# A change to a kernel

A Trainium2 kernel in Tile. Each change is traced through the code before it is run; then its result is given, and at the end why.

## The inputs

From the reference program:

~~~python
D_MODEL = 2048
BATCH = 1
SEQ = 512
DEPTH = 1
PLE_DIM = 256
MIX_WIDTH = D_MODEL
LRU_WIDTH = MIX_WIDTH // 2
LRU_BLOCKS = 16
LRU_BLOCK_DIM = LRU_WIDTH // LRU_BLOCKS
CONV_WIDTH = 4
LRU_C = 8.0
HEAD_DIM = 64
N_HEADS = (MIX_WIDTH - LRU_WIDTH) // HEAD_DIM
N_KV = 4
HEADS_PER_KV = N_HEADS // N_KV
KV_W = N_KV * HEAD_DIM
CMP_LEN = 32
CMP_STRIDE = 16
CMP_HIDDEN = 256
SEL_BLOCK = 64
N_SELECT = 16
N_LOCAL_FORCED = 2
WINDOW = 512
Q_BLOCK = 128
SEL_Q_CHUNK = 32
N_BUCKETS = 32
MAX_DISTANCE = 128
D_FF = 4 * D_MODEL
NORM_EPS = 1e-6
NEG_INF = -1e30
FORCE_SCORE = 1e4
IN_SIZES = (LRU_WIDTH, LRU_WIDTH, N_HEADS * HEAD_DIM, KV_W, KV_W, KV_W, KV_W, KV_W, KV_W, 3 * N_HEADS)
IN_DIM = sum(IN_SIZES)
SPLIT_POINTS = tuple(int(v) for v in np.cumsum(IN_SIZES)[:-1])
kernel_name = "hymba_rglru_nsa_hybrid_layer"
~~~

The reference program's inputs, by name, type and shape:

~~~text
x: float32 [1, 512, 2048]
p: float32 [1, 1, 512, 256]
norm_mix_pre: float32 [1, 2048]
norm_mix_post: float32 [1, 2048]
norm_mlp_pre: float32 [1, 2048]
norm_mlp_post: float32 [1, 2048]
w_in: float32 [1, 2048, 4656]
conv_w: float32 [1, 4, 1024]
conv_b: float32 [1, 1024]
lru_wa: float32 [1, 16, 64, 64]
lru_ba: float32 [1, 16, 64]
lru_wx: float32 [1, 16, 64, 64]
lru_bx: float32 [1, 16, 64]
lru_lambda: float32 [1, 1024]
cmp_pe_k: float32 [1, 32, 64]
cmp_w1_k: float32 [1, 2048, 256]
cmp_w2_k: float32 [1, 256, 64]
cmp_pe_v: float32 [1, 32, 64]
cmp_w1_v: float32 [1, 2048, 256]
cmp_w2_v: float32 [1, 256, 64]
rel_bias: float32 [32, 16]
gnorm_lru: float32 [1, 1024]
gnorm_nsa: float32 [1, 1024]
w_out: float32 [1, 2048, 2048]
mlp_w1: float32 [1, 2048, 8192]
mlp_w2: float32 [1, 8192, 2048]
ple_gate: float32 [1, 2048, 2048]
ple_proj: float32 [1, 256, 2048]
~~~

## The kernel

This version passes the check below. Parts that the changes do not touch are left out, as marked.

~~~python
import math
from contextlib import ExitStack
import numpy as np
import concourse.bass as bass
import concourse.tile as tile
from concourse import mybir
F32 = mybir.dt.float32
F32R = mybir.dt.float32r
AF = mybir.ActivationFunctionType
ALU = mybir.AluOpType
AX = mybir.AxisListType
P = 128
S = 512
D = 2048
KT = D // P
DFF = 8192
LW = 1024
NH = 16
NG = 4
R = 4
HD = 64
NB = 4
NCMP = 31
# ... lines 24 to 28 left out
FW = 10
F0, F1, F2 = -11.75, -48, -3
NTAB = 1039
H = S // 2
PRIO = 20000
SL = 0.7
RMT = 11.5
WO = (-12, -11, -10, -9, -7, -5)
NPL = 6
# ... lines 38 to 61 stand in the diff
QL = 1.0
HA = (-5, 6.5, 7, 12, 17.5, 18.5)
HSC = (0, 2, 4, 4)
# ... lines 65 to 76 left out
GP = (7,)
# ... lines 78 to 83 left out
RO1 = 0.5
HO = 2.75
RF0 = 1.75
# ... lines 87 to 140 stand in the diff
ORDER = (1, 2, 6, 7, 5, 4, 3)
NAME = {1: "11", 2: "12", 6: "s2", 7: "21", 5: "s1", 3: "s2", 4: "22"}
GC1 = 0.7978845608028654 * 0.044715
GC0 = 0.7978845608028654
V_MIXPRE, V_MIXPOST, V_MLPPRE, V_MLPPOST = 0, 16, 32, 48
V_GLRU, V_GNSA, V_CW, V_CB, V_BA, V_BX, V_LAM = 64, 72, 80, 112, 120, 128, 136
V_N = 144
RIGHT = "right"
def f32(ap):
    return ap.bitcast(F32)
def rev(ap):
    dims = [list(d) for d in ap.ap]
    step, n = dims[-1]
    dims[-1] = [-step, n]
    return bass.AP(tensor=ap.tensor, offset=ap.offset + step * (n - 1), ap=dims)
class Strip:
    def __init__(self, src, mm, lo=None):
        self.src, self.mm, self.lo = src, mm, lo
class Build:
    def __init__(self, tc, ctx, A, out):
        self.tc, self.nc, self.ctx, self.A, self.out = tc, tc.nc, ctx, A, out
        self.T, self.hooks, self.strips, self.wait, self.hl, self.cur = {}, {}, [], [], {}, []
        self.now = None
    def pool(self, name, bufs=1, side=None, space=None, ctx=None):
        kw = {"reuse_waits": "tile"}
        if side is not None:
            kw["side"] = side
        if space is not None:
            kw["space"] = space
        if space == bass.MemoryType.DRAM:
            del kw["reuse_waits"]
        return (ctx or self.ctx).enter_context(self.tc.tile_pool(name=name, bufs=bufs, **kw))
    def split(self, hi, lo, src, gain=None, eng=None):
        nc = self.nc
        if gain is None:
            nc.scalar.activation(hi, src, AF.Copy)
            (eng or nc.vector).tensor_tensor(lo, src, f32(hi), op=ALU.subtract)
        else:
            nc.scalar.activation(hi, src, AF.Copy, scale=gain)
            nc.vector.scalar_tensor_tensor(lo, src, gain, f32(hi), op0=ALU.mult, op1=ALU.subtract)
    def mm3(self, ps, whi, wlo, ahi, alo, start, stop):
        mm = self.nc.tensor.matmul
        mm(ps, whi, ahi, start=start, stop=False)
        mm(ps, whi, alo, start=False, stop=False)
        mm(ps, wlo, ahi, start=False, stop=stop)
    def at(self, j, fn, *a):
        key = math.floor(4 * j + 0.5)
        assert self.now is None or key > self.now, (key, self.now)
        self.hooks.setdefault(key, []).append((fn, a))
    def fire(self, key):
        self.now = key
        for fn, a in self.hooks.pop(key, []):
            fn(*a)
    def flush(self):
        for w in self.wait:
            w[1](*w[2:])
        self.wait = []
    def go(self):
        n = len(self.strips)
        j = min(self.hooks) // 4
        while j < n or self.wait or self.hooks:
# ... lines 202 to 209 left out
            for _ in range(2):
                if self.wait and self.wait[0][0] in self.T:
                    w = self.wait.pop(0)
# ... lines 213 to 220 left out
    def raw_tile(self):
        return self.wp.tile([P, 1024], F32, tag="raw", name="raw", bufs=5)
    def sum_tile(self, name="wsum"):
        return self.wp.tile([P, 1024], F32, tag="wsum", name=name, bufs=3)
    def bank(self, tag="mm"):
        ring, n = self.rings[tag]
        self.rings[tag][1] += 1
        b = ring[n % len(ring)]
        return self.ps.tile([P, S], F32, tag=f"b{b}", name="ps_" + tag, bufs=1)
# ... lines 230 to 232 left out
    def unit(self, shape=(P, 2, 2, H)):
        n = self.T["un"]
        self.T["un"] = n + 1
        return self.unit_y(shape) if n % 24 < 10 else self.unit_x(shape)
    def unit_x(self, shape=(P, 2, 2, H)):
        return self.T["cx"].tile(list(shape), F32R, tag="cx", name="cx", bufs=14)
    def unit_y(self, shape=(P, 2, 2, H)):
        return self.T["cy"].tile(list(shape), F32R, tag="cy", name="cy", bufs=10)
    def z_tile(self, name="z"):
        return self.T["zp"].tile([P, 2, S], F32, tag="z", name=name, bufs=self.T["zb"])
    def add_plain(self, base, src, acts, evict, cond, offs=(-7, -6, -5, -4)):
        q, st = {}, {}
        n = len(src)
        def load(i, c):
            q[i, c] = self.z_tile("zw").rearrange("p a n -> p (a n)") if n == 2 and c and cond == "Rm" else self.raw_tile()
            self.nc.sync.dma_start(q[i, c], src[i][:, c * 1024:(c + 1) * 1024])
        def mms(j, i, s, k):
            if i not in st:
                st[i] = self.bank()
            hi, lo = self.hl[j]
# ... lines 253 to 255 left out
        def mm(i, s):
            def f(j, k):
                if s == 0:
                    if i == 0:
                        for x in range(n):
                            mms(j + x, x, 0, k)
                else:
                    mms(j, i, s, k)
                if s == 3 and k == 3:
                    self.wait.append((cond, evict, i, st[i], st))
            return f
        for c, oo in enumerate((offs, (-3, 1, 2, 3) if n == 4 else (-5, -4))):
            for i in range(n):
                self.at(base + oo[i], load, i, c)
# ... lines 270 to 284 stand in the diff
            t = self.sum_tile()
            q["s1"] = t[:, :n]
            if n == 512:
# ... lines 288 to 297 left out
    def add_pair(self, n, q, units, sink, last=False, lo=lambda p: None, extra=()):
        st = {}
        extra = list(extra)
        nk = n // 512
        def mm(p, s):
            def f(j, k):
                if s == 0 and k == 0:
                    if not self.cur:
                        self.cur = [self.bank().rearrange("p (a n) -> p a n", a=2)]
                    self.cur.append(("sn", sink, p, self.cur[0][:, len(self.cur) - 1, :], st))
                hi, lo = self.hl[j]
                u = units[p][2 * s + k // 2]
                self.mm3(self.cur[-1][3], hi[:, k * P:(k + 1) * P], lo[:, k * P:(k + 1) * P], u[:, k % 2, 0, :],
                         u[:, k % 2, 1, :], s + k == 0, s == nk - 1 and k == 3)
                if s == nk - 1 and k == 3 and (len(self.cur) == 3 or last and p == ORDER[-1]):
                    self.wait += self.cur[1:]
                    self.cur = []
            return f
# ... lines 316 to 323 left out
    def pair_a(self, b, src, m, units, sink, last=False, first=False, offs=None, lo=lambda p: None, extra=()):
        q = {}
        for nm, o in zip(("11", "12", "21", "22"), offs or PA):
            self.at(b + (o // 2 if first else o), self.load_a, q, src, m, nm)
        for o, which in zip(WSA, (1, 2, 3)):
# ... lines 329 to 341 stand in the diff
            T["zctx"].close()
        T["zctx"], T["zb"] = ExitStack(), zb
        T["zp"] = self.pool("z", side=RIGHT, ctx=T["zctx"])
    def open_sn(self, ctx):
        self.T["sn"] = self.pool("sn", side=RIGHT, ctx=ctx)
    def snap(self, st, nm):
        st[nm] = self.T["sn"].tile([P, H], F32, tag="sn" + nm, name="sn" + nm, bufs=1)
        return st[nm]
    def z_evict(self, p, ps, st, z=None):
# ... lines 351 to 353 left out
        z1, z2 = st["z"][:, 0, :], st["z"][:, 1, :]
# ... lines 355 to 359 left out
            v.tensor_tensor(self.snap(st, "u2"), ps, st["p1"], op=ALU.add)
# ... lines 361 to 370 left out
    def square_sum(self, m, y, sq):
# ... lines 372 to 379 left out
    def add_square(self, p, out, a, b, sq, rows):
        for r, c in self.done(p):
            self.nc.vector.tensor_tensor(out[:, r, c], a[:, r, c], b[:, r, c], op=ALU.add)
            self.nc.scalar.activation(sq[:, r, c], out[:, r, c], AF.Square)
        if p == ORDER[-1]:
# ... lines 385 to 396 stand in the diff
        if i == 1:
            nc.gpsimd.tensor_tensor(y11, y12, y11, op=ALU.subtract)
        elif i == 2:
            nc.vector.tensor_tensor(t2, y22, y11, op=ALU.subtract)
        elif i == 3:
            nc.gpsimd.tensor_tensor(y12, y22, y12, op=ALU.subtract)
        else:
            nc.vector.tensor_tensor(y21, y21, t2, op=ALU.subtract)
    def combo_split(self, p, Y, t2, u, eng=None):
        y11, y12, y21, y22 = Y[0][:, :, :H], Y[0][:, :, H:], Y[1][:, :, :H], Y[1][:, :, H:]
        src = {1: y11, 2: y21, 6: t2, 7: y12, 5: y11, 3: y22, 4: y21}[p]
        self.split(u[:, :, 0, :], u[:, :, 1, :], src, eng=eng)
# ... lines 409 to 411 left out
    def prep_g(self, p):
# ... lines 413 to 417 left out
    def prep_a(self, ua, p, inside=False, scale=True, lo=None):
        v, g = self.nc.vector, self.nc.gpsimd
        rb = self.T["R"]
        Y = [(self.y[i], self.y[4 + i]) for i in range(4)]
        scale = scale and p in (1, 2)
        if scale:
# ... lines 424 to 431 stand in the diff
        if p == 6:
            tt = self.sum_tile("t2").rearrange("p (x a n) -> p x a n", x=2, a=2)
        def ready(i):
            if scale and i:
                self.y_scale(v, p - 1, 0, i, rb)
# ... lines 437 to 445 left out
    def rms_a(self, accs, n, name):
        nc = self.nc
        ps = self.bank("t")
# ... lines 449 to 453 left out
        v, s, r0, e, r, _ = (sm[:, i, :] for i in range(6))
# ... lines 455 to 462 left out
    def rms_b(self, name):
        nc = self.nc
        r = self.T["r" + name]
        ps2 = self.bank("t")
# ... lines 467 to 473 stand in the diff
        self.nc.scalar.activation(self.scrap, self.ones, AF.Sqrt)
    def run(self):
        tc, nc, A = self.tc, self.nc, self.A
        cp = self.cp = self.pool("const")
        self.wp = self.pool("w")
        self.vec = cp.tile([P, V_N], F32, name="vec")
        self.ident = cp.tile([P, P], F32, name="ident")
        self.ones = cp.tile([P, 1], F32, name="ones")
        nc.vector.memset(self.ones, 1.0)
        self.scrap = cp.tile([P, 1], F32, name="scrap")
        self.msum = cp.tile([P, S], F32, name="msum")
# ... lines 485 to 492 stand in the diff
        with tc.high_priority(offset=PRIO), tc.manual_schedule():
            self.front()
# ... lines 495 to 498 left out
            for nm in ("fbctx", "zctx", "snctx", "yctx", "cyctx", "cxctx"):
                self.T[nm].close()
    def open_cy(self, un=0):
        T = self.T
        T["un"] = un
        T["cyctx"] = ExitStack()
# ... lines 505 to 515 stand in the diff
        T["y"] = self.pool("y", side=RIGHT, ctx=T["yctx"])
        self.y = [self.y_tile(m) for m in range(KT // 2)]
    def y_tile(self, m, dt=F32):
        return self.T["y"].tile([P, 2, S], dt, tag=f"y{m}", name=f"y{m}", bufs=1)
    def y_row(self, k):
        return self.y[k // 2][:, k % 2]
    def front(self):
        nc, A, T, at = self.nc, self.A, self.T, self.at
        v, g, act, pe = nc.vector, nc.gpsimd, nc.scalar, nc.tensor
        V = self.vec
        self.use_banks(mm=(0, 1, 2, 3), s=(4, 5), t=(6, 7))
# ... lines 527 to 530 left out
        up = [self.unit((P, 2, S)) for _ in range(KT)]
        gw = T["x2"].tile([P, KT, P], F32R, name="gw")
        sq_last = []
        wv = {}
        vps, gps = [], []
        xs = self.y_row
        def load_x(k):
# ... lines 538 to 545 left out
        def split_gate():
            src = T["graw"][:, :768].rearrange("p (k n) -> p k n", n=48)
            act.activation(gw[:, :, 0:48], src, AF.Copy)
            v.tensor_tensor(gw[:, :, 64:112], src, f32(gw[:, :, 0:48]), op=ALU.subtract)
        def x_step(k):
            gain = V[:, V_MIXPRE + k:V_MIXPRE + k + 1]
            self.split(up[k][:, 0], up[k][:, 1], xs(k), gain=gain)
        def x_square(k):
            sq = self.msum if k == 0 else T["x2"].tile([P, S], F32, tag="sq", name="sq", bufs=3)
            act.activation(sq, xs(k), AF.Square)
            if k == KT - 1:
# ... lines 557 to 564 stand in the diff
                gps.append(self.bank("s"))
            hi, lo = self.hl[j]
            u = up[j]
            t = slice(q * P, (q + 1) * P)
            pe.matmul(vps[q], u[:, 0, t], hi, start=j == 0, stop=False)
            pe.matmul(vps[q], u[:, 0, t], lo, start=False, stop=False)
            pe.matmul(vps[q], u[:, 1, t], hi, start=False, stop=j == KT - 1)
            if q == 3:
                for x in range(2):
                    pe.matmul(gps[0], gw[:, j, :], u[:, x], start=j + x == 0, stop=j + x == KT)
# ... lines 575 to 581 stand in the diff
            rc = T["ra"][:, t:t + 1]
            act.activation(o[:, :, :HD], src, AF.Copy, scale=rc)
            v.scalar_tensor_tensor(o[:, :, HD:], src, rc, f32(o[:, :, :HD]), op0=ALU.mult, op1=ALU.subtract)
            self.store(self.vv_d[t], f32(o))
        def gate_evict():
# ... lines 587 to 602 left out
        for i in range(8):
# ... lines 604 to 606 left out
            for k in (2 * i + 1, 2 * i + 2):
                if k < KT:
                    at(-7 if i < 4 else -6, load_x, k)
        at(GT, split_gate)
        at(-2, lambda: nc.sync.dma_start(self.ident, A["ident"]))
        at(-2, lambda: nc.sync.dma_start(self.msk, A["cmask"]))
# ... lines 613 to 635 stand in the diff
            self.gatec = keep.tile([P, NB, NH], F32, name="gatec")
            self.open_z(3)
# ... lines 638 to 675 stand in the diff
        t = self.T["oh", o] = self.T["bp"].tile([P, 528], F32, tag="oh", name="oh", bufs=3)
        nc.vector.memset(t[NBUCK:NBUCK + 1, 512:512 + NH], NEG)
        nc.sync.dma_start(t[:NBUCK, 512:512 + NH], A["rel_bias"])
        nc.sync.dma_start(t[:NBUCK + 1, :n], A["onehot"][:, S * o:S * o + n])
    def bias_table(self, o):
# ... lines 681 to 683 left out
        ps = self.bank("s")
# ... lines 685 to 690 left out
    def softplus(self):
# ... lines 692 to 698 left out
        nc.scalar.activation(e, al, AF.Exp, scale=-1.0)
# ... lines 700 to 708 left out
        self.sp8 = self.cp.tile([P, 2, 8], F32, name="sp8")
        v.tensor_scalar(self.sp8[:, 0, :], q, 8.0, None, op0=ALU.mult)
# ... lines 711 to 722 stand in the diff
        t = {}
        def tl(nm, shape=(P, S)):
            t[nm] = self.lp.tile(list(shape), F32, tag=nm, name="l_" + nm, bufs=1)
            return t[nm]
        def tr(nm, shape=(P, S)):
            return tl(nm, shape).bitcast(F32R)
        def col(o):
            return V[:, o + i:o + i + 1]
        def g1():
# ... lines 732 to 735 left out
            act.activation(tl("xc"), t["u"], AF.Identity, scale=V[:, V_CW + 24 + i:V_CW + 25 + i], bias=col(V_CB))
        def v2():
            xc, u = t["xc"], t["u"]
            for k in (2, 1, 0):
                s = 3 - k
# ... lines 741 to 748 stand in the diff
            act.activation(tr("xh"), t["xc"], AF.Copy)
        def v4():
            v.tensor_tensor(tr("wl", (P, 2, P)), t["raw"], t["wh"], op=ALU.subtract)
            v.tensor_tensor(tr("xl"), t["xc"], t["xh"], op=ALU.subtract)
# ... lines 753 to 757 left out
        def a6():
            for x, (nm, bo) in enumerate((("r", V_BA), ("ig", V_BX))):
                act.activation(tl(nm), t["pg", x], AF.Sigmoid, bias=col(bo))
        def a7():
            r, a, th = t["r"], tl("xh"), tl("xl")
# ... lines 763 to 772 stand in the diff
            v.scalar_tensor_tensor(z2, z2, 1.0, t["g"], op0=ALU.add, op1=ALU.mult)
        def a9():
            act.activation(t["xl"], t["xl"], AF.Sqrt)
        def v10():
            a, th, h = t["xh"], t["xl"], t["ig"]
            v.tensor_tensor(th, th, h, op=ALU.mult)
            v.tensor_tensor_scan(h, a, th, 0.0, op0=ALU.mult, op1=ALU.add)
            v.scalar_tensor_tensor(h, h, 0.5, t["z2"], op0=ALU.mult, op1=ALU.mult)
        def a12():
            act.activation(self.msum if i == 0 else t["r"], t["ig"], AF.Square)
# ... lines 783 to 791 stand in the diff
        nc, A, T = self.nc, self.A, self.T
        T["kctx"] = ExitStack()
        kp = self.kp = self.pool("cmp", side=RIGHT, ctx=T["kctx"])
# ... lines 795 to 800 left out
    def close_compress(self):
        self.T["kctx"].close()
    def compress(self, kv, b):
        nc, A, at = self.nc, self.A, self.at
        v, act, pe = nc.vector, nc.scalar, nc.tensor
        N = NG * NCMP
        q, bb, T = {}, {}, {}
        def load(i):
            q[i] = self.raw_tile()
            nc.sync.dma_start(q[i], A["cmp_w1_v" if kv else "cmp_w1_k"][:, i * 1024:(i + 1) * 1024])
        def load_z():
# ... lines 812 to 815 left out
        def block(i):
            bh, bl = (self.kp.tile([P, 4, NG, NCMP], F32R, tag=x, name=x, bufs=2) for x in ("bh", "bl"))
            bb[i] = bh, bl
            for x in range(4):
                j = 4 * i + x
                src = T["ck"][:, :, 2 * j:2 * j + 16 * (NCMP - 1) + 1:16]
# ... lines 822 to 824 left out
        def mm(s):
            def f(j, k):
# ... lines 827 to 830 left out
                hi, lo = self.hl[j]
# ... lines 832 to 840 left out
        def gelu():
            t = T["t"] = self.sum_tile("cz")
            z, z2 = t[:N, :256], t[:N, 256:512]
# ... lines 844 to 850 left out
        def turn():
# ... lines 852 to 862 left out
        def second():
# ... lines 864 to 870 left out
            else:
                pk = self.bank("t")
                hk = T["t"][:, 512:]
# ... lines 874 to 934 stand in the diff
            T["arctx"] = ExitStack()
            self.ar = self.pool("ar", side=RIGHT, ctx=T["arctx"])
# ... lines 937 to 965 stand in the diff
            T["snctx"] = ExitStack()
            self.open_sn(T["snctx"])
            T["ylctx"] = ExitStack()
            self.yl = self.pool("yl", side=RIGHT, ctx=T["ylctx"])
        at(b3 + 0.25, switch4)
        yl = {}
        sq_last = T["ysq"] = []
# ... lines 973 to 992 stand in the diff
        nc.vector.memset(f32(self.kcd), 0.0)
        self.vcb = self.ar.tile([P, R, P], F32R, name="vcb")
# ... lines 995 to 1000 left out
        for s, _, fn in sorted(todo, key=lambda x: x[:2]):
            self.at(j0 + rate * s, fn)
        self.at(j0 + rate * max(x[0] for x in todo) + BK, lambda: self.use_banks(mm=(0, 1, 2, 3, 4, 5), t=(6, 7)))
    def group(self, g, B, add):
        nc, T = self.nc, self.T
        v, po, act, pe = nc.vector, nc.gpsimd, nc.scalar, nc.tensor
        mm = pe.matmul
        al, ar = self.al_tile, self.ar_tile
# ... lines 1009 to 1012 left out
        def load():
            t["ka"] = self.raw_tile().rearrange("p (b n) -> p b n", b=2)
            for e in range(2):
                nc.sync.dma_start(t["ka"][half[e]], self.z_d[4 + g].rearrange("(b p) n -> p b n", b=2))
            t["qa"] = self.raw_tile().rearrange("p (b n) -> p b n", b=2)
            nc.sync.dma_start(t["qa"], self.z_d[8 + 2 * g:10 + 2 * g].rearrange("a p n -> p a n"))
# ... lines 1019 to 1092 left out
        for o, fn in zip(GA, (load, load_cmp, q_turn, k_hi, kc_hi, k_lo, kc_lo, c_score, c_bias, c_turn, c_min, c_exp, c_sum,
                              vc_hi, vc_lo, c_norm, c_back, c_hi, c_lo)):
# ... lines 1095 to 1102 left out
    def al_tile(self, tag, shape=(P, S), dt=F32, bufs=1):
        return self.al.tile(list(shape), dt, tag=tag, name="al_" + tag, bufs=bufs)
    def ar_tile(self, tag, shape=(P, S), dt=F32, bufs=1):
        return self.ar.tile(list(shape), dt, tag=tag, name="ar_" + tag, bufs=bufs)
    def head(self, g, r, B, add, t, Q):
        nc, T = self.nc, self.T
        v, pool, act, pe = nc.vector, nc.gpsimd, nc.scalar, nc.tensor
        mm = pe.matmul
        al, ar = self.al_tile, self.ar_tile
        h = 4 * g + r
        PP, X, st = {}, {}, {}
# ... lines 1114 to 1162 left out
        def hi(x):
# ... lines 1164 to 1171 left out
        def lo(x):
# ... lines 1173 to 1191 left out
        mine, other = slice(64 * e, 64 * e + 64), slice(64 * (1 - e), 64 * (1 - e) + 64)
        i = 2 * g + r // 2
        def out_a():
# ... lines 1195 to 1210 stand in the diff
                pool.tensor_tensor(self.msum, self.msum, X["sq"], op=ALU.add)
        for o, fn in zip(HA, (load_tb, total, norm, pv_c, out_a, out_b)):
            add(B + o, fn)
# ... lines 1214 to 1222 left out
    def ple_units(self):
# ... lines 1224 to 1227 left out
    def add_ple(self, strips, cond):
# ... lines 1229 to 1231 left out
        def load(i):
            q[i] = self.raw_tile()[:, :512]
            nc.sync.dma_start(q[i], self.A["ple_proj"][i])
        def mm(i):
            ps = []
            def f(j, k):
                if k % 2 == 0:
                    ps.append(self.bank())
                hi, lo = self.hl[j]
                u = self.T["pu"]
                for x in range(2) if k % 2 == 0 else ():
                    sl = slice((k + x) * P, (k + x + 1) * P)
                    self.mm3(ps[-1], hi[:, sl], lo[:, sl], u[x][:, 0], u[x][:, 1], x == 0, x == 1)
                if k == 3:
                    self.wait.append((cond, out, i, ps))
            return f
# ... lines 1248 to 1253 left out
        for x, i in enumerate(strips):
            self.at(b - 8 + x, load, i)
            self.strips.append(Strip(lambda i=i: q[i], mm(i)))
    def back(self):
        nc, A, T, at = self.nc, self.A, self.T, self.at
# ... lines 1259 to 1265 stand in the diff
            self.flush()
            T["ylctx"].close()
            self.open_z(2)
            up.extend(self.unit((P, 2, S)) for _ in range(KT))
        def ro():
            self.rms_a([self.msum] + T["ysq"], D, "o")
        xs = self.y_row
        def x_tile():
            return T["x2"].tile([P, 2, S], F32, tag="xt", name="xt", bufs=2)
        def load_x(k):
# ... lines 1276 to 1290 left out
        def h1_d(k):
# ... lines 1292 to 1300 left out
        def plain_a(m0):
            def f(i, ps, st):
                if i % 2 == 0:
                    st["z"] = x_tile()
                t = st["z"][:, i % 2]
                v.tensor_tensor(t, ps, T["Rm"], op=ALU.mult)
                v.scalar_tensor_tensor(t, t, 0.0, t, op0=ALU.max, op1=ALU.mult)
                if i % 2:
                    self.store(self.f_d[m0 + i - 1:m0 + i + 1].rearrange("a p n -> p a n"), st["z"])
            return f
        def sink_a(m):
            def f(p, ps, st):
                z = self.z_evict(p, ps, st)
                if z is not None:
                    zf = z.rearrange("p a n -> p (a n)")
                    v.scalar_tensor_tensor(zf, zf, 0.0, zf, op0=ALU.max, op1=ALU.mult)
                    self.store(self.f_d[m:m + 2].rearrange("a p n -> p a n"), z)
            return f
        def open_fb():
            T["x2ctx"].close()
            T["fbctx"] = ExitStack()
            T["fb"] = self.pool("fb", side=RIGHT, ctx=T["fbctx"])
        bk = len(self.strips)
# ... lines 1324 to 1333 stand in the diff
            if k >= 8 and k % 2 == 0:
                at(h1_at(k - 7) + 3.75, load_x, k)
            at(max(h1_at(k) + GE, b0 + GE0), h1_e, k)
            for i, fn in enumerate((h1_a, h1_b, h1_c, h1_d)):
# ... lines 1338 to 1341 left out
        ua = {}
# ... lines 1343 to 1377 left out
        def add_full(c, m):
            q, st = {}, []
            b = len(self.strips)
            def load(h):
                q[h] = self.raw_tile()
                nc.sync.dma_start(q[h], A["mlp_w2"][c, m][:, h * 1024:(h + 1) * 1024])
            def mm(s):
                def f(j, k):
                    if s + k == 0:
                        st.append(self.bank())
                    hi, lo = self.hl[j]
                    u = ub[c][4 * s + k]
                    self.mm3(st[0], hi[:, k * P:(k + 1) * P], lo[:, k * P:(k + 1) * P], u[:, 0], u[:, 1],
                             s + k == 0, s == 3 and k == 3)
                    if s == 3 and k == 3:
                        self.wait.append(("j", out_b, c, m, st[0]))
                return f
# ... lines 1395 to 1409 left out
        last = len(self.strips)
# ... lines 1411 to 1445 left out
        def plain_g(i, ps, st, m0=0):
# ... lines 1447 to 1507 left out
def T_close(T, nm):
    return lambda: T[nm].close()
# ... lines 1510 to 1524 left out
    A = {}
# ... lines 1526 to 1533 left out
    kv = 256
# ... lines 1535 to 1542 left out
    A["w_in"] = _tiles(w[:, cols])
    vc = []
# ... lines 1545 to 1552 left out
        A[n] = b.reshape(P, 1024)
    A["cmp_pe"] = np.stack([i[n][0].reshape(16, P).T for n in ("cmp_pe_k", "cmp_pe_v")], axis=1)
    for n in ("cmp_w1_k", "cmp_w1_v"):
        A[n] = i[n][0].reshape(16, P, 256).transpose(1, 0, 2).reshape(P, 16 * 256)
# ... lines 1557 to 1560 left out
    A["w_out"] = _tiles(i["w_out"][0])
    A["mlp_w1"] = _tiles(i["mlp_w1"][0])
# ... lines 1563 to 1579 left out
    A = {n: np.ascontiguousarray(a) for n, a in layout({k: np.asarray(v) for k, v in inputs.items()}).items()}
# ... lines 1581 to 1585 left out
~~~

## The check

Each version is built for the chip and then run in the instruction-level simulator with its race detector on. The run must end, and the outputs must be finite and agree with the reference within bounds. A version can fail by a data race, a semaphore race, a deadlock, NaN or inf, wrong values, a read of memory that it has not written, or a refusal by the build. The simulator fills memory that was never written with NaN and refuses most reads of bytes that still belong to an earlier tile. Tile gives a tile its slot at its first write; tiles of one tag take their slots in the order in which the code first writes them, while other ready work may be reordered; a deadlock over slots is found when the kernel is built.

## Change 1, to the kernel above

~~~diff
--- before.py
+++ after.py
@@ -38,24 +38,11 @@
 NPG = 6
 G6 = (-7, -6)
 G4 = 21
-LT = (0, 2.5, 4.25, 6, 6, 9.5, 9.5, 10.5, 11.5, 11.5, 12, 15.5, 15.5, 17.5, 20.5)
+LT = (0, 1, 2, 2.75, 3, 4.5, 5, 5.5, 6, 6, 6.75, 8, 8.5, 9.5, 10.5)
 PA = (-12, -11, -10, -9, -8, -6)
 S4 = 4.5
 SX = 8.0
-PB = (-13, -9, -8, -1)
 WSA = (-3.5, -2.25, -0.75)
-WSB = (-3.5, -2.5, -1.5, 0.5)
-PC = (-9, -7.0, -5, -1)
-PD = (-9, -8, -7, -7.0, -4.5, -3)
-PE = (-12, -11, -10, -9, -5, -3.5)
-CL0 = (-8, -3, 2, 7)
-CL1 = (-6, -1, 4, 9)
-CB0 = (-3, 3, 9, 15)
-CB1 = (1, 7, 13, 19)
-CZ = (-9, -5)
-CT0 = (22, 28, 30)
-CT1 = (22, 28, 30)
-FO = (-8, -7, -6.5, -5.75, -4.75, -4.5, -4.25, -4, -3, -1, 0)
 GA = (-11, -10, -7, -5, -5, -4, -4, -0.25, 0.75, 1.75, 2.75, 3.75, 4.75, 6, 6.5, 5.75, 7.75, 8.75, 9.25)
 GV = (8.75, 9.75, 10.75)
 GQ = (-6, -6, -6, -1.5)
@@ -87,54 +74,31 @@
 RF1 = 0.5
 SF = 0.7
 PMG = (13.5, 15, 18, 20)
-PXG = (9, 10, 11, 13)
 PLE1 = 5
 BK = -0.5
 XQ = -3.75
 GT = -3.75
-SB = 44
+SB = 32
+PP0 = 12
+FW1 = 8
 GTT = 3
-LO1 = (7,3)
 X0 = 6
 X1 = 2.5
-XG = 3
-XGS = 0.3
 XS = 0.45
-PX = (9, 10, 11, 13, 16, 18, 20)
-RL0 = 2.5
-RL1 = 1.5
-UO = 0
-LO6 = (5,3)
-LO7 = ()
-LO8 = (6,5)
-SLO = ()
-SL1 = (5,)
-N0 = -13
-N1 = 0.5
-N2 = 3
-N3 = 1
-NO = (-6, -5, -4.5, -4.25, -4, -3.75, -3.5, -3, -2, -1, 0)
-US = -9.5
-U2 = 0.5
-UM = 1
-FY = -13
+N0 = -7.5
+N1 = 0.75
+N2 = 1.25
 Q0 = 10
-LRU0 = 19
-LSP = 16
+LRU0 = 9.5
 BMM = (2, 3)
 BO = (0,)
 BS = (4, 5)
 BT = (6, 7, 1)
-PM = 14.5
 GE = 8
 GE0 = 8
-PS = 2
-J0 = 3.5
-RATE = 0.27
-LOP = (4,)
-LOF = (1,2,6,7,5,4,3)
+J0 = 2
+RATE = 0.165
 HS = 6.75
-C0 = -0.25
 TURNS = ((0, 0), (0, 1), (1, 0), (1, 1), (0, 2))
 HL = 5
 AHEAD = HL - 1
@@ -270,15 +234,33 @@
         for s in range(4):
             for i in range(n):
                 self.strips.append(Strip(lambda i=i, s=s: q[i, s // 2][:, (s % 2) * 512:(s % 2 + 1) * 512], mm(i, s)))
+    def add_col(self, src, units, evict, lead=FW, extra=()):
+        q, st, extra = {}, [], list(extra)
+        b, n, step = len(self.strips), src.shape[-1] // 512, 2 if extra else 1
+        def load(h):
+            q[h] = self.raw_tile()
+            self.nc.sync.dma_start(q[h], src[:, h * 1024:(h + 1) * 1024])
+        def mm(s):
+            def f(j, k):
+                if s + k == 0:
+                    st.append(self.bank())
+                hi, lo = self.hl[j]
+                u = units[4 * s + k]
+                self.mm3(st[0], hi[:, k * P:(k + 1) * P], lo[:, k * P:(k + 1) * P], u[:, 0], u[:, 1],
+                         s + k == 0, s == n - 1 and k == 3)
+                if s == n - 1 and k == 3:
+                    self.wait.append(("zp", evict, st[0]))
+            return f
+        for h in range(n // 2):
+            self.at(b + 2 * h * step - lead, load, h)
+        for s in range(n):
+            self.strips.append(Strip(lambda s=s: q[s // 2][:, (s % 2) * 512:(s % 2 + 1) * 512], mm(s)))
+            if extra:
+                self.strips.append(extra.pop(0))
     def load_a(self, q, src, m, nm):
         r, c = int(nm[0]) - 1, int(nm[1]) - 1
         q[nm] = self.raw_tile()
         self.nc.sync.dma_start(q[nm], src[m + r][:, c * 1024:(c + 1) * 1024])
-    def load_b(self, q, srcs):
-        for r in range(2):
-            t = self.raw_tile()
-            self.nc.sync.dma_start(t, srcs[r])
-            q[f"{r + 1}1"], q[f"{r + 1}2"] = t[:, :512], t[:, 512:]
     def sums(self, q, n, which):
         g = self.nc.vector
         if which == 1:
@@ -329,13 +311,6 @@
             self.at(b + o, self.sums, q, 1024, which)
         self.at(b + (SX if extra else S4), self.sums, q, 1024, 4)
         self.add_pair(1024, q, units, sink, last, lo, extra)
-    def pair_b(self, b, srcs, units, sink, last=False, offs=None, lo=lambda p: None):
-        q = {}
-        offs = offs or PB
-        self.at(b + offs[0], self.load_b, q, srcs)
-        for o, which in zip(WSB, (1, 2, 3, 4)):
-            self.at(b + o, self.sums, q, 512, which)
-        self.add_pair(512, q, units, sink, last, lo)
     def open_z(self, zb):
         T = self.T
         if "zctx" in T:
@@ -385,12 +360,6 @@
             rows.extend(sq[:, i] for i in range(2))
     def store(self, dst, src, delay=1):
         self.at(self.now / 4 + delay, lambda: self.nc.scalar.dma_start(dst, src))
-    def to_dram(self, dst):
-        def f(p, ps, st):
-            z = self.z_evict(p, ps, st)
-            if z is not None:
-                self.store(dst.rearrange("a p n -> p a n"), z)
-        return f
     def combo_sum(self, i, Y, t2):
         nc = self.nc
         y11, y12, y21, y22 = Y[0][:, :, :H], Y[0][:, :, H:], Y[1][:, :, :H], Y[1][:, :, H:]
@@ -424,8 +393,6 @@
             self.y_scale(v, p - 1, 0, 0, rb)
         if p == ORDER[-1] and inside:
             ua[p] = [self.y_tile(i, F32R).rearrange("p a (x n) -> p a x n", x=2) for i in range(4)]
-        elif p == ORDER[-1]:
-            ua[p] = [self.T["cmb2"].tile([P, 2, 2, H], F32R, tag="c2", name="c2", bufs=4) for _ in range(4)]
         else:
             ua[p] = [self.unit() for _ in range(4)]
         t2 = {}
@@ -467,7 +434,7 @@
         for t in range(NB):
             nc.tensor.matmul(ps2[:, t * P:(t + 1) * P], r[:, t:t + 1].to_broadcast([P, P]), self.ident,
                              start=True, stop=True)
-        rb = self.cp.tile([P, S], F32, tag="rb", name="rb" + name, bufs=1)
+        rb = self.rl if name == "l" else self.cp.tile([P, S], F32, tag="rb", name="rb" + name, bufs=1)
         nc.scalar.activation(rb, ps2, AF.Copy)
         self.T["R"] = self.T["R" + name] = rb
     def sqrt_table(self):
@@ -485,8 +452,7 @@
         self.ps = self.pool("ps", space=bass.MemoryType.PSUM)
         self.rings = {}
         dp = self.pool("dram", space=bass.MemoryType.DRAM)
-        for nm, shape in (("bv_d", [NH, NTAB]), ("z_d", [16, P, S]), ("ylru_d", [8, P, S]), ("o_d", [8, P, S]),
-                          ("y1_d", [KT, P, S]), ("h1_d", [KT, P, S]), ("h2_d", [KT, P, S]),
+        for nm, shape in (("bv_d", [NH, NTAB]), ("z_d", [16, P, S]), ("y1_d", [KT, P, S]), ("h1_d", [KT, P, S]), ("h2_d", [KT, P, S]),
                           ("f_d", [DFF // P, P, S]), ("pp_d", [KT, P, S])):
             setattr(self, nm, dp.tile(shape, F32, name=nm))
         self.vv_d = dp.tile([NB, P, 8, P], F32, name="vv_d")
@@ -505,11 +471,6 @@
         T["cy"] = self.pool("cy", ctx=T["cyctx"])
         T["x2ctx"] = ExitStack()
         T["x2"] = self.pool("x2", ctx=T["x2ctx"])
-    def open_cmb2(self):
-        T = self.T
-        T["x2ctx"].close()
-        T["c2ctx"] = ExitStack()
-        T["cmb2"] = self.pool("cmb2", ctx=T["c2ctx"])
     def open_y(self):
         T = self.T
         T["yctx"] = ExitStack()
@@ -557,8 +518,6 @@
                 sq_last.append(sq)
             elif k:
                 g.tensor_tensor(self.msum, self.msum, sq, op=ALU.add)
-        def x_gain(k):
-            act.activation(xs(k), xs(k), AF.Copy, scale=V[:, V_MIXPRE + k:V_MIXPRE + k + 1])
         def v_mm(j, q):
             if j == 0 and q == 0:
                 vps.extend(self.bank() for _ in range(4))
@@ -575,7 +534,7 @@
                 if j == KT - 1:
                     for i in range(4):
                         self.wait.append(("zp", v_evict, i))
-                    self.wait.append(("sn", gate_evict))
+                    self.wait.append(("zp", gate_evict))
         def v_evict(t):
             o = self.T["zp"].tile([P, 8, P], F32R, tag="z", name="vvo", bufs=self.T["zb"])
             src = vps[t].rearrange("p (b d) -> p b d", d=HD)
@@ -613,23 +572,16 @@
         for k in range(KT):
             at(-3.75 + XS * (k - 1) if k else -5, x_step, k)
             at(XQ + XS * (k - 1), x_square, k)
-            at(XG + XGS * k, x_gain, k)
             self.strips.append(Strip(lambda k=k: wv[k - k % 2][:, (k % 2) * 512:(k % 2 + 1) * 512], v_mm))
         at(4, self.softplus)
         at(X0 - 0.25, self.sqrt_table)
         at(X0, lambda: self.rms_a([self.msum] + sq_last, D, "a"))
         at(X0 + X1, self.rms_b, "a")
-        ua = {}
-        for p, j in zip(ORDER, PXG):
-            at(j, self.prep_g, p)
-        for p, j in zip(ORDER, PX):
-            at(j, self.prep_a, ua, p)
-        at(16, self.open_cmb2)
         def post_prep():
             T["yctx"].close()
             T["snctx"] = ExitStack()
-            self.open_sn(T["snctx"])
             keep = self.pool("keep", side=RIGHT, ctx=T["snctx"])
+            self.rl = keep.tile([P, S], F32, name="rl")
             self.vct = keep.tile([P, NG, HD], F32, name="vct")
             self.kcT = keep.tile([P, NG, NCMP], F32, name="kcT")
             self.gate = keep.tile([P, NB, 48], F32, name="gate")
@@ -638,38 +590,47 @@
             T["fctx"] = ExitStack()
             T["bctx"] = ExitStack()
             T["bp"] = self.pool("bias", side=RIGHT, ctx=T["bctx"])
-        at(22.5, post_prep)
+        at(PP0, post_prep)
+        at(17.25, lambda: T["x2ctx"].close())
         at(15.75, lambda: self.use_banks(mm=(5, 6, 0, 1, 2, 3), s=(4,), t=(7,)))
         at(SB, lambda: self.use_banks(mm=(0, 1, 2, 3), s=(4, 5), t=(6, 7)))
         for o in range(3):
-            at(24 + 2 * o, self.bias_load, o)
-            at(28 + 2 * o, self.bias_table, o)
+            at(13 + o, self.bias_load, o)
+            at(19 + 2 * o, self.bias_table, o)
         order = ["kc", "vc", "k0", "k1", 0, 1, 2, 3, 4, 5, 6, 7, "q1", "q2", "q3"]
         order.insert(Q0, "q0")
         mt = {"kc": 0, "vc": 2, "k0": 4, "k1": 6, "q0": 24, "q1": 26, "q2": 28, "q3": 30}
         zr = {"kc": 0, "vc": 2, "k0": 4, "k1": 6, "q0": 8, "q1": 10, "q2": 12, "q3": 14}
         pos = {}
+        def proj(nm, r, st):
+            def f(ps):
+                if r == 0:
+                    st.append(self.z_tile())
+                v.tensor_tensor(st[0][:, r], ps, T["Ra"], op=ALU.mult)
+                if r and nm in mt:
+                    self.store(self.z_d[zr[nm]:zr[nm] + 2].rearrange("a p n -> p a n"), st[0])
+                elif r:
+                    T["lz", nm] = st[0]
+            return f
         for nm in order:
             b = pos[nm] = len(self.strips)
-            offs = PD if nm in ("k1", 0) else PE if nm != "kc" else None
-            if nm in mt:
-                self.pair_a(b, A["w_in"], mt[nm], ua, self.to_dram(self.z_d[zr[nm]:zr[nm] + 2]), first=nm == "kc",
-                            lo=lambda p, nm=nm: g if nm == "kc" and p in LO1 else None, last=nm == "q3", offs=offs,
-                            extra=self.compress(int(nm[1]), b) if nm in ("k0", "k1") else ())
-            else:
-                self.pair_a(b, A["w_in"], 8 + 2 * nm, ua, self.lru_sink(nm), offs=offs,
-                            lo=lambda p: g if p in LOP else None)
-        at(pos["vc"] + 4.25, T_close(T, "bctx"))
-        at(pos["vc"] + 4.5, self.open_compress)
-        at(pos[0] + 10, self.close_compress)
-        at(pos[0] + 10.25, self.open_lru)
+            m = mt[nm] if nm in mt else 8 + 2 * nm
+            extra = self.compress(int(nm[1]), b) if nm in ("k0", "k1") else []
+            st = []
+            for r in range(2):
+                self.add_col(A["w_in"][m + r], up, proj(nm, r, st), extra=extra[4 * r:4 * r + 4])
+        at(pos["vc"] + 0.5, T_close(T, "bctx"))
+        at(pos["vc"] + 0.75, self.open_compress)
+        at(pos[0] + 6, self.close_compress)
+        at(pos[0] + 6.25, self.open_lru)
+        T["u1"] = []
         for i in range(8):
-            self.lru_tile(i, pos[0] + LRU0 + LSP * i)
-        end = pos[0] + LRU0 + LSP * 7 + 22
+            self.lru_tile(i, pos[i] + LRU0)
+        end = pos[7] + LRU0 + LT[-1] + 1
         at(end + 0.25, T_close(T, "fctx"))
-        at(end + RL0 - 0.25, self.sqrt_table)
-        at(end + RL0, lambda: self.rms_a([self.msum], LW, "l"))
-        at(end + RL0 + RL1, self.rms_b, "l")
+        at(end + 0.5, self.sqrt_table)
+        at(end + 0.75, lambda: self.rms_a([self.msum], LW, "l"))
+        at(end + 2, self.rms_b, "l")
     def bias_load(self, o):
         nc, A = self.nc, self.A
         n = min(S, NTAB - S * o)
@@ -711,12 +672,6 @@
         v.tensor_scalar(self.sp8[:, 1, :], q, -8.0, None, op0=ALU.mult)
     def open_lru(self):
         self.lp = self.pool("lru", side=RIGHT, ctx=self.T["fctx"])
-    def lru_sink(self, i):
-        def f(p, ps, st):
-            z = self.z_evict(p, ps, st)
-            if z is not None:
-                self.T["lz", i] = z
-        return f
     def lru_tile(self, i, j):
         nc, A, V = self.nc, self.A, self.vec
         v, g, act = nc.vector, nc.gpsimd, nc.scalar
@@ -741,8 +696,7 @@
                 v.scalar_tensor_tensor(xc[:, s:], u[:, :S - s], V[:, V_CW + 8 * k + i:V_CW + 8 * k + i + 1], xc[:, s:],
                                        op0=ALU.mult, op1=ALU.add)
         def g2():
-            g.tensor_scalar(t["z2"], t["z2"], GC1, GC0, op0=ALU.mult, op1=ALU.add)
-            g.tensor_tensor(t["z2"], t["z2"], t["g"], op=ALU.mult)
+            v.scalar_tensor_tensor(t["z2"], t["z2"], GC0 / GC1, t["g"], op0=ALU.add, op1=ALU.mult)
         def a3():
             act.activation(tl("z2"), t["g"], AF.Square)
             act.activation(tr("wh", (P, 2, P)), t["raw"], AF.Copy)
@@ -763,10 +717,10 @@
             act.activation(a, r, AF.Exp, scale=self.sp8[:, 1, i:i + 1])
             act.activation(th, r, AF.Tanh, scale=self.sp8[:, 0, i:i + 1])
         def b7():
-            act.activation(t["z2"], t["z2"], AF.Tanh)
+            act.activation(t["z2"], t["z2"], AF.Tanh, scale=GC1)
             act.activation(t["r"], t["xh"], AF.Square)
         def g7():
-            g.tensor_tensor(t["ig"], t["ig"], t["xc"], op=ALU.mult)
+            v.tensor_tensor(t["ig"], t["ig"], t["xc"], op=ALU.mult)
         def v8():
             th, z2 = t["xl"], t["z2"]
             v.scalar_tensor_tensor(th, t["r"], 1.0, th, op0=ALU.add, op1=ALU.mult)
@@ -783,9 +737,10 @@
         def g13():
             h = t["ig"]
             if i:
-                g.tensor_tensor(self.msum, self.msum, t["r"], op=ALU.add)
-            g.tensor_scalar(h, h, col(V_GLRU), 1.0, op0=ALU.mult, op1=ALU.mult)
-            self.store(self.ylru_d[i], h, 2)
+                v.tensor_tensor(self.msum, self.msum, t["r"], op=ALU.add)
+            u = self.unit_x((P, 2, S))
+            self.T["u1"].append(u)
+            self.split(u[:, 0], u[:, 1], h, gain=col(V_GLRU))
         for o, fn in zip(LT, (g1, v2, a3, g2, v4, p5, a6, a7, b7, g7, v8, a9, v10, a12, g13)):
             self.at(j + o, fn)
     def open_compress(self):
@@ -874,61 +829,30 @@
                 for c in range(2):
                     pe.matmul(pk[:, :N], self.w2k[:, c, :], hk[:, c * N:(c + 1) * N], start=c == 0, stop=c == 1)
                 v.tensor_copy(self.kcT.rearrange("p g n -> p (g n)"), pk[:, :N])
-        d = 2 * kv
         for i in range(4):
-            at(b + (CL0, CL1)[kv][i], load, i)
-            at(b + (CB0, CB1)[kv][i], block, i)
-        at(b + CZ[kv], load_z)
-        for o, fn in zip((CT0, CT1)[kv], (gelu, turn, second)):
+            at(b + 4 * i - 8, load, i)
+            at(b + 4 * i - 2, block, i)
+        at(b - 5, load_z)
+        for o, fn in zip((17, 19, 21), (gelu, turn, second)):
             at(b + o, fn)
-        return [None] * d + [Strip(lambda s=s: q[s // 2][:, (s % 2) * 512:(s % 2 + 1) * 512], mm(s)) for s in range(8)]
-    def load_y(self, i, src):
-        t = self.T["fy"][i] = self.fp.tile([P, 2, 2, S], F32, tag="fy", name="fy", bufs=2)
-        for a in range(2):
-            k0 = 4 * a + 2 * i
-            self.nc.sync.dma_start(t[:, a], src[k0:k0 + 2].rearrange("a p n -> p a n"))
-    def scale_y(self, i):
-        Y = self.T["fy"][i].rearrange("p a b n -> p (a b) n")
-        for x, e in ((0, self.nc.vector), (2, self.nc.gpsimd)):
-            e.tensor_tensor(Y[:, x:x + 2], Y[:, x:x + 2], self.T["R"].unsqueeze(1).to_broadcast([P, 2, S]), op=ALU.mult)
-    def prep_o(self, u, x, early=(), slow=()):
-        if x == -2:
-            self.T["t2"] = self.sum_tile("t2").rearrange("p (x a n) -> p x a n", x=2, a=2)
-        for i in range(2):
-            fy = self.T["fy"][i]
-            Y = fy[:, 0], fy[:, 1]
-            t2 = self.T["t2"][:, i] if x in (-2, -4, 6) else None
-            if x < 0:
-                self.combo_sum(-x, Y, t2)
-            else:
-                un = self.unit_y() if x in early else self.unit_x()
-                u.setdefault(x, []).append(un)
-                self.combo_split(x, Y, t2, un, self.nc.gpsimd if x in slow else None)
-    def open_fy(self):
-        T = self.T
-        T["fy"] = {}
-        T["fyctx"] = ExitStack()
-        self.fp = self.pool("fy", side=RIGHT, ctx=T["fyctx"])
+        return [Strip(lambda s=s: q[s // 2][:, (s % 2) * 512:(s % 2 + 1) * 512], mm(s)) for s in range(8)]
     def mid(self):
         nc, A, T, at = self.nc, self.A, self.T, self.at
         v, g, act = nc.vector, nc.gpsimd, nc.scalar
         b2 = len(self.strips)
-        b3 = b2 + 56
-        def w_src(m, c):
-            return [A["w_out"][m + r][:, c * 1024:(c + 1) * 1024] for r in range(2)]
-        u1 = {}
-        at(b2 + FY - 0.5, self.open_fy)
-        for i in range(2):
-            at(b2 + FY, self.load_y, i, self.ylru_d)
-            at(b2 + US + i * U2, self.scale_y, i)
-        for o, x in zip(FO, (1, 2, -1, -3, -2, 6, -4, 7, 5, 4, 3)):
-            at(b2 + o, self.prep_o, u1, x, (), SL1)
+        b3 = b2 + 32
+        def y1_out(m):
+            def f(ps):
+                if m % 2 == 0:
+                    T["y1z"] = self.z_tile()
+                v.tensor_tensor(T["y1z"][:, m % 2], ps, T["Rl"], op=ALU.mult)
+                if m % 2:
+                    self.store(self.y1_d[m - 1:m + 1].rearrange("a p n -> p a n"), T["y1z"])
+            return f
         def switch():
-            T["c2ctx"].close()
             T["cyctx"].close()
             self.use_banks(mm=BMM, o=BO, s=BS, t=BT)
         def switch2():
-            T["fyctx"].close()
             self.open_z(1)
             T["alctx"] = ExitStack()
             self.al = self.pool("al", ctx=T["alctx"])
@@ -937,29 +861,24 @@
             self.attn_const()
         at(b2, switch)
         at(b2 + 1.25, switch2)
-        for i in range(8):
-            self.pair_b(b2 + 7 * i, w_src(2 * i, 0), u1, self.to_dram(self.y1_d[2 * i:2 * i + 2]), last=i == 7,
-                        offs=PC if i else PB,
-                        lo=lambda p, i=i: g if p in (LOF if i < 6 else LO6 if i < 7 else LO7) else None)
+        for m in range(KT):
+            self.add_col(A["w_out"][m][:, :1024], T["u1"], y1_out(m), FW1)
+        T["u2"] = u2 = []
         self.attention(b2 + J0, RATE)
-        u2 = {}
         def switch3():
             T["arctx"].close()
             T["alctx"].close()
-            self.open_cy(KT - 6)
-            self.open_fy()
+            self.open_cy()
+            for i in (6, 7):
+                u = self.unit((P, 2, S))
+                u2.append(u)
+                self.split(u[:, 0], u[:, 1], T["o67"][:, i - 6], gain=self.vec[:, V_GNSA + i:V_GNSA + i + 1])
         at(b3 + N0, switch3)
-        for i in range(2):
-            at(b3 + N0 + 0.5, self.load_y, i, self.o_d)
-            at(b3 + N0 + N1 + N2 + N3 + i / 2, self.scale_y, i)
         at(b3 + N0 + 0.5, self.sqrt_table)
         at(b3 + N0 + N1, lambda: self.rms_a([self.msum] + T["osq"], LW, "n"))
         at(b3 + N0 + N1 + N2, self.rms_b, "n")
-        for o, x in zip(NO, (1, 2, -1, -3, -2, 6, -4, 7, 5, 4, 3)):
-            at(b3 + o, self.prep_o, u2, x, (1, 2, 6, 7, 5), SLO)
         def switch4():
             self.flush()
-            T["fyctx"].close()
             T.pop("zctx").close()
             T["snctx"].close()
             self.open_y()
@@ -973,20 +892,22 @@
         def load_yl(m):
             yl[m] = self.yl.tile([P, 2, S], F32, tag="yl", name="yl", bufs=2)
             nc.sync.dma_start(yl[m], self.y1_d[m:m + 2].rearrange("a p n -> p a n"))
-        def o_sink(m):
-            def f(p, ps, st):
-                z = self.z_evict(p, ps, st, self.y[m // 2])
-                if m == KT - 2:
-                    self.add_square(p, st["z"], st["z"], yl[m], yl[m], sq_last)
-                elif z is not None:
-                    v.tensor_tensor(z, z, yl[m], op=ALU.add)
-                    at(T["j"] + 2, self.square_sum, m, z, yl[m])
+        def y_out(m):
+            def f(ps):
+                y, l = self.y_row(m), yl[m - m % 2][:, m % 2]
+                v.tensor_tensor(y, ps, T["Rn"], op=ALU.mult)
+                v.tensor_tensor(y, y, l, op=ALU.add)
+                act.activation(self.msum if m == 0 else l, y, AF.Square)
+                if m >= KT - 2:
+                    sq_last.append(l)
+                elif m:
+                    v.tensor_tensor(self.msum, self.msum, l, op=ALU.add)
             return f
-        for i in range(8):
-            b = b3 + 7 * i
-            self.pair_b(b, w_src(2 * i, 1), u2, o_sink(2 * i), last=i == 7,
-                        lo=lambda p, i=i: g if p in LO8 and i == 0 else None)
-            at(b + 1, load_yl, 2 * i)
+        for m in range(KT):
+            b = len(self.strips)
+            self.add_col(A["w_out"][m][:, 1024:], u2, y_out(m))
+            if m % 2 == 0:
+                at(b + 0.5, load_yl, m)
     def attn_const(self):
         nc = self.nc
         self.kcd = self.ar.tile([P, 2, R, P], F32R, name="kcd")
@@ -1195,16 +1116,20 @@
             X["om"] = ar("om")
             act.activation(X["om"][mine], X["po"][other], AF.Copy)
         def out_b():
+            if e == 0 and i == 6:
+                T["o67"] = self.sum_tile("o67").rearrange("p (a n) -> p a n", a=2)
             if e == 0:
-                T["ot"] = ar("ot")
+                T["ot"] = T["o67"][:, i - 6] if i >= 6 else ar("ot")
             v.tensor_tensor(rev(T["ot"][mine]), X["po"][mine], X["om"][mine], op=ALU.add)
         def square():
             X["sq"] = self.msum if i == 0 else self.sum_tile("sq")[:, :S] if i == 7 else ar("om")
             act.activation(X["sq"], T["ot"], AF.Square)
         def square_sum():
             o = T["ot"]
-            pool.tensor_scalar(o, o, self.vec[:, V_GNSA + i:V_GNSA + i + 1], 1.0, op0=ALU.mult, op1=ALU.mult)
-            self.store(self.o_d[i], o, 0.5)
+            if i < 6:
+                u = self.unit_x((P, 2, S))
+                T["u2"].append(u)
+                self.split(u[:, 0], u[:, 1], o, gain=self.vec[:, V_GNSA + i:V_GNSA + i + 1])
             if i == 7:
                 T["osq"].append(X["sq"])
             elif i:
@@ -1259,7 +1184,7 @@
         v, g, act = nc.vector, nc.gpsimd, nc.scalar
         V = self.vec
         b0 = len(self.strips)
-        at(b0 - 14, self.ple_units)
+        at(b0 - 7, self.ple_units)
         self.add_ple(range(PLE1), "j")
         up, sq_last = [], []
         def open_back():
@@ -1324,10 +1249,10 @@
         at(b0, open_back)
         at(b0 + 0.25, self.sqrt_table)
         for k in range(0, 8, 2):
-            at(b0 - 6 if k < 4 else b0 + 2, load_x, k)
+            at(b0 - 3 if k < 4 else b0 + 2, load_x, k)
         at(b0 + RO0, ro)
         at(b0 + RO0 + RO1, self.rms_b, "o")
-        self.add_plain(bk, [A["mlp_w1"][m] for m in range(4)], up, plain_a(0), "Rm", (-12, -11, -10, -9))
+        self.add_plain(bk, [A["mlp_w1"][m] for m in range(4)], up, plain_a(0), "Rm", (-8.5, -7.5, -6.5, -5.5))
         if NPL > 4:
             self.add_plain(bk + 16, [A["mlp_w1"][m] for m in range(4, NPL)], up, plain_a(4), "Rm", (-7, -6))
         for k in range(KT):
~~~

### Trace

1. The hunks, in diff order.
   - Constants: `LT` shortened, `SB` 44→32, new `PP0`, `FW1`, new `N0..N2`, `LRU0`, `J0`, `RATE`; Strassen offsets dropped.
   - `add_col` added (raw tiles, one PSUM bank, `wait` cond "zp"); `load_b`, `pair_b`, `to_dram`, the `cmb2` branch and pool removed.
   - `rms_b`: "l" writes `self.rl`, not tag "rb".
   - DRAM `ylru_d`, `o_d` removed.
   - Front: `x_gain` and preps removed, gate cond "sn"→"zp", `post_prep` at 12, `x2ctx` closed at 17.25, `proj` evictions scaled by `Ra`.
   - LRU: gelu rescaled, gpsimd work moved to vector, `g13` writes a `cx` unit.
   - Compress times; `mid` with `u1`, `u2` and `y_out`; attention `o67` in tag "wsum"; `back` offsets.

2. Strip positions. Sixteen v strips come first. A pair is 2×4=8 strips, and k0 and k1 take 16 through `extra`. So kc=16, vc=24, k0=32, k1=48, 0=64, 1=72, ..., 5=104, q0=112, 6=120, 7=128, q1=136, q2=144, q3=152, b2=160, b3=192, b0=224. The literal `b3 = b2 + 32` equals 16 columns of 2 strips.

3. Does `add_col` index correctly? For w_in n=4, and `units[4*s+k]` runs 0..15 over `up`. For w_out halves n=2, giving 0..7 over eight units. Loads cover h=0..n//2-1 and `q[s // 2]` matches them. With extras, four per column come from `extra[4*r:4*r+4]`, eight in total. The output [P,512] fp32 is one bank, the Trainium skill's limit for a matmul (PSUM page). `start` is true only at s+k=0, and each bank holds one group.

4. Scaling. `up` is x times gain, unnormalised; `proj` multiplies by `T["Ra"]`, written at 8.5. The first proj eviction follows strip 19. `T["Rl"]` is written at end+2 = 128+9.5+10.5+1+2 = 151, and first read after strip 161. `Rn` is written at 192-7.5+2 = 186.5, and read after 193.
   Does "rb" with bufs=1 lose `Ra` early? "l" goes to `self.rl`, so the next rb tile comes at 186.5, after the last `Ra` reader near 160. `rl` sits in `keep`, closed in `switch4` only after `self.flush()`.

5. Unit slots: `cx` 14, `cy` 10. `open_cy` has default `un=0`; the first call is left out. From 0, `up` takes 10 cy and 6 cx. `u1` takes 8 cx through `unit_x`: 6+8=14, exactly full. `u2` entries 0..5 take cx while u1 lives; `up` is read last at strip 159, before attention's outputs begin, so six slots are free. `switch3` calls `open_cy()`; units 6 and 7 take cy. `back`'s 16 units from un=2 are 8 cy and 8 cx; the cx ones fit in u1's released slots. If `ple_units` takes two units first, the split is 6 and 10, and the excess waits for u2, whose PE readers end before b0 while the writes start at b0+3.75.

6. `T["u1"]` is created in `front`, filled by `g13` at pos[i]+20: 84 for i=0, 148 for i=7. Its first PE read is at 160. `u2` gets i=0..5 from `square_sum`, then 6 and 7 at 184.5; first read at 192. Both lists are passed by reference, so late filling is seen.

7. LRU tags have bufs=1, the period is 8 and the length 10.5. Does tile i+1 take slots too soon? Its g1 at +8 takes xc, last read by i's `g7` at 6. Its a3 at +10 takes z2, wh and xh; z2 and xh are last read by v10 at 8.5. Its v4 at +11 takes xl, last read at 8.5. Its a6 at +13 takes r and ig, last read by g13 at 10.5. No overlap. z tile i lives from pos+4 to v8 at pos+16.25; with 3 slots the fourth tile comes at pos+28.

8. Gelu: (g²+GC0/GC1)·g with Tanh scale GC1 equals the former argument. The operands are SBUF tiles and immediates on VectorE, which is legal.

9. Compress. Strip s sits at b+2s+1 and block i is made at b+4i-2, needed at b+4i+1. Block i+2 at b+4i+6 follows block i's last strip at b+4i+3, so bufs=2 holds. kc is stored near 25, and `load_z` is at 27; vc is stored near 33, and its load is at 43. The kv=1 `second` is at 69, before the pool closes at 70. Bias tables run at 19, 21 and 23, and the pool closes at 24.5.

10. Raw slots (5). A plain column's tile lives about 7 strips (lead 10, split 4 ahead) at one load per 2 strips: about 3.5. In k0/k1 columns and compress together give about 4. At 54, tiles loaded at 46, 48, 50, 52 and 54 make 5, the first released about then. Mid has 2.5 plus ka and qa, which live some 1.2 strips. Loads are issued in firing order, so a late slot delays the queue, and the older readers are already issued.

11. z slots at the v evictions: four tiles, three slots, with stores on the ACT queue one strip later. Could the fourth ACT write precede the store that frees it? At two pops per strip (`for _ in range(2)`), v_evict 2 and 3 come a strip after 0 and 1, when the first store fires. The surrounding loop is left out.
    Mid's z has one slot: the store follows the odd eviction by one strip, the next even eviction by two.

12. Gate: `gps` holds an s bank, popped after the four v evictions, about 17; `bias_table` needs bank 4 at 19. `self.gate` exists from 12. `gw` in x2 is last read at strip 15, and x2 closes at 17.25. It lies above cy, so the stack order holds.

13. y closes at 12; the last `x_step` and `x_square` fire near 2.55, and `x_gain` and the preps are gone. On the right side keep, z 12 KiB and bias about 6 KiB replace y's 32 KiB. Later cmb2 and fy are absent, so space shrinks.

14. Attention must end before `switch3`: (24.5-2)/0.165 = 136 units. Sixteen heads at 6.75 put the last base about 101; with an 11-unit lead and 20.5 tail this is near 133. It fits by this estimate; the list itself is left out.
    `o67` is a wsum tile in the `w` pool, so it survives the closing of ar. It and the i=7 `sq` occupy two of three slots. Both halves of each row are written by `out_b` for e=0 and 1 before `square`. `rev` uses the view's own offset.

15. `y_out`: `yl` loads at b+0.5, after switch4 at b3+0.25. `T["zp"]` stays a key after `T.pop("zctx")`, so the cond still opens. y1_d row 15 is stored near 193 and loaded at 220.5. `l` is read, then squared into; `sq_last` holds rows 14 and 15, and `msum` the rest. All 16 rows are counted.
    Its last rows are read by `ro` after `ylctx` closes; how the builder orders that is not printed.

16. Weighing. No certain fault appears. The riskiest access is `g13`'s new cx unit while `up` is live, closed by `n % 24 < 10` with 6+8=14 slots if the unseen first call starts at 0. The remaining doubts are the unseen end of attention against `switch3` and the pop loop. The forecast is a pass; a slot deadlock is the likeliest alternative.

Verdict before the run: it passes the check (chance of passing: 73 in 100).

### Result

The version passed the check. It also gave the right result on a Trainium2 chip.

## Why change 1 passed

A near version deadlocked:

~~~text
DeadlockException: Deadlock detected!
Tile raw_7284 (needed by I-7285, InstDMACopy from kernel.py::212) is waiting for a slot of tag 'raw' (without tag= or offset=, a tile's tag is its name) of pool 'w' (bufs=5); all of that tag's slots are held by raw_7219, raw_7239, raw_7262, raw_7264, raw_7282.
If the tiles on a line above must be live at the same time, raise bufs= for their tag or give some of them another tag.
  line 1507, in kernel: build(nc, A)
  line 1499, in build: with tile.TileContext(nc) as tc:
~~~

From that version to this one:

~~~diff
--- before.py
+++ after.py
@@ -1253,5 +1253,5 @@
         at(b0 + RO0, ro)
         at(b0 + RO0 + RO1, self.rms_b, "o")
-        self.add_plain(bk, [A["mlp_w1"][m] for m in range(4)], up, plain_a(0), "Rm", (-12, -11, -10, -9))
+        self.add_plain(bk, [A["mlp_w1"][m] for m in range(4)], up, plain_a(0), "Rm", (-8.5, -7.5, -6.5, -5.5))
         if NPL > 4:
             self.add_plain(bk + 16, [A["mlp_w1"][m] for m in range(4, NPL)], up, plain_a(4), "Rm", (-7, -6))
~~~

The tight place is the `raw` tag of pool `w`, with five slots, where `mid` hands over to `back`. The code fixes the count: for `offs`, `add_plain` loads four raw tiles, and each stays live until both its halves are used. With `bk` at 229 by the printed appends, `(-8.5, -7.5, -6.5, -5.5)` puts these loads at 220.5 to 223.5. If `add_ple` starts from 224 (that line is left out), its five loads fall at 216 to 220. Its strips are split from 220 on, four ahead, so each plain load finds a slot just freed, and with it the count is five.

The near version's `(-12, -11, -10, -9)` put them at 217 to 220, among the PLE loads, the first of them before the last w_out column's tile is free (its two strips are split at 218 and 219). At 218 the last column, three PLE tiles, the tile of `ple_units` and one plain tile would already be six; a second plain tile is a seventh. The message shows that shape: five holders, a waiting sixth, and near-adjacent ids (raw_7262 with raw_7264, raw_7282 with raw_7284). It names the waiting load by its line: counted through the diff, whose first two hunks drop 36 lines, `kernel.py::212` is the `dma_start` in `load` of `add_plain`. It does not name the holders' loads, so their assignment is likely only. The ids 7219, 7239, 7262 and 7282 step by about 20, close to one strip's instructions, which fits loads of successive strips better than a column tile loaded at 212. The deciding rule, that a load cannot wait for a slot whose release depends on work queued behind that load, is inferred from the message, which reports only the waiting tile and the holders.

The trace in hindsight. The pass was reached without the deciding count. Step 10 treated the raw ring but stopped at mid. It never added the PLE and plain loads around 216 to 224, though step 1 listed "`back` offsets". Its 2.5 for mid fits only the `y1_out` columns, with lead `FW1` = 8; the `y_out` columns take the default lead of 10 and hold about 3.5. Its words "a late slot delays the queue, and the older readers are already issued" are false as a general safeguard: in the near version the wait for the sixth raw tile was a deadlock, found by the build. Its own k0/k1 count of five at 54 recounts correctly. Step 16 rightly ranked a slot deadlock as the likeliest failure, without naming the tag. The pass settles the doubts of steps 5, 11, 14 and 15, which rested on left-out lines: the first `open_cy` call, the pop loop, the end of attention and `ylctx`.

To carry over. When a change shifts load offsets around a phase boundary, count for each load the live tiles of its tag across both phases, including every prefetch of the next phase, and check that the slot's last reader does not depend on that load or on anything queued behind it.
